# A change to a kernel

A Trainium2 kernel in raw Bass. Each change is traced through the code before it is run; then its result is given, and at the end why.

## The inputs

From the reference program:

~~~python
D_MODEL = 1024
BATCH = 1
SEQ = 256
DEPTH = 2
N_MIXERS = 2
D_PLE = 256
D_FF = 2816
GLA_HEADS = 4
GLA_DK = D_MODEL // 2 // GLA_HEADS
GLA_DV = D_MODEL // GLA_HEADS
GLA_KEY = GLA_HEADS * GLA_DK
GLA_VAL = GLA_HEADS * GLA_DV
GLA_GATE_RANK = 16
GLA_TAU = 16.0
GLA_CHUNK = 64
GLA_IN = 2 * GLA_KEY + 2 * GLA_VAL + GLA_GATE_RANK
LRU_WIDTH = (D_MODEL * 3) // 2
LRU_BLOCKS = 6
LRU_BLOCK_DIM = LRU_WIDTH // LRU_BLOCKS
LRU_CONV = 4
LRU_C = 8.0
DN_ALPHA = (2.0 * DEPTH) ** 0.25
DN_BETA = (8.0 * DEPTH) ** -0.25
LN_EPS = 1e-5
N_GLA = (DEPTH + 1) // 2
N_LRU = DEPTH // 2
kernel_name = "hybrid_gla_rglru_macaron_deepnorm"
_drawn_inputs = setup_inputs
def setup_inputs(seed: int = 0) -> dict:
    key = jax.random.key(seed)
    ks = jax.random.split(key, 24)
    f32 = jnp.float32
    def nrm(k, shape, scale):
        return jax.random.normal(k, shape, f32) * scale
    a0 = jax.random.uniform(ks[19], (N_LRU, LRU_WIDTH), f32, 0.9, 0.999) ** (1.0 / LRU_C)
    lru_lambda = jnp.log(a0) - jnp.log1p(-a0)
    return {
        "x": nrm(ks[0], (BATCH, SEQ, D_MODEL), 1.0),
        "p": nrm(ks[1], (DEPTH, BATCH, SEQ, D_PLE), 1.0),
        "ln_g": 1.0 + nrm(ks[2], (DEPTH, 3, D_MODEL), 0.02),
        "ln_b": nrm(ks[3], (DEPTH, 3, D_MODEL), 0.02),
        "ffn_w_in": nrm(ks[4], (DEPTH, 2, D_MODEL, 2 * D_FF), D_MODEL ** -0.5),
        "ffn_w_out": nrm(ks[5], (DEPTH, 2, D_FF, D_MODEL), DN_BETA * D_FF ** -0.5),
        "gla_w_in": nrm(ks[6], (N_GLA, D_MODEL, GLA_IN), D_MODEL ** -0.5),
        "gla_w_gate_up": nrm(ks[7], (N_GLA, GLA_GATE_RANK, GLA_KEY), GLA_GATE_RANK ** -0.5),
        "gla_b_gate": nrm(ks[8], (N_GLA, GLA_KEY), 0.1),
        "gla_norm_g": 1.0 + nrm(ks[9], (N_GLA, GLA_DV), 0.02),
        "gla_w_out": nrm(ks[10], (N_GLA, GLA_VAL, D_MODEL), DN_BETA * GLA_VAL ** -0.5),
        "lru_w_in": nrm(ks[11], (N_LRU, D_MODEL, 2 * LRU_WIDTH), D_MODEL ** -0.5),
        "lru_conv_w": nrm(ks[12], (N_LRU, LRU_CONV, LRU_WIDTH), LRU_CONV ** -0.5),
        "lru_conv_b": nrm(ks[13], (N_LRU, LRU_WIDTH), 0.02),
        "lru_w_a": nrm(ks[14], (N_LRU, LRU_BLOCKS, LRU_BLOCK_DIM, LRU_BLOCK_DIM), LRU_BLOCK_DIM ** -0.5),
        "lru_b_a": nrm(ks[15], (N_LRU, LRU_BLOCKS, LRU_BLOCK_DIM), 0.02),
        "lru_w_i": nrm(ks[16], (N_LRU, LRU_BLOCKS, LRU_BLOCK_DIM, LRU_BLOCK_DIM), LRU_BLOCK_DIM ** -0.5),
        "lru_b_i": nrm(ks[17], (N_LRU, LRU_BLOCKS, LRU_BLOCK_DIM), 0.02),
        "lru_lambda": lru_lambda,
        "lru_w_out": nrm(ks[18], (N_LRU, LRU_WIDTH, D_MODEL), DN_BETA * LRU_WIDTH ** -0.5),
        "ple_w_gate": nrm(ks[20], (DEPTH, D_MODEL, D_MODEL), D_MODEL ** -0.5),
        "ple_b_gate": nrm(ks[21], (DEPTH, D_MODEL), 0.02),
        "ple_w_proj": nrm(ks[22], (DEPTH, D_PLE, D_MODEL), DN_BETA * D_PLE ** -0.5),
    }
def setup_inputs(seed=0):
    import zlib
    import numpy as np
    out = dict(_drawn_inputs(seed))
    spreads = {}
    factors = {'gla_w_gate_up': 2.98,
     'gla_b_gate': 7.034,
     'gla_norm_g': 26.401,
     'lru_conv_b': 3.261,
     'lru_b_a': 64.0,
     'lru_b_i': 56.319,
     'ple_b_gate': 8.0}
    for name, (base, spread) in spreads.items():
        noise = np.random.default_rng([zlib.crc32(name.encode()), seed]).standard_normal(out[name].shape)
        drawn = base * np.exp(spread * noise) if base else spread * noise
        out[name] = __import__('jax').numpy.asarray(drawn.astype(out[name].dtype))
    for name, factor in factors.items():
        out[name] = (out[name] * factor).astype(out[name].dtype)
    return out
~~~

## The kernel

This version passes the check below. Parts that the changes do not touch are left out, as marked.

~~~python
from contextlib import ExitStack
import numpy as np
import concourse.bass as bass
from concourse import mybir
F32 = mybir.dt.float32
F32R = mybir.dt.float32r
U8 = mybir.dt.uint8
ALU = mybir.AluOpType
ACT = mybir.ActivationFunctionType
P = 128
T = 256
TT = T // P
D = 1024
KD = D // P
HALF = 512
HT = HALF // P
F = 2816
KF = F // P
CHUNKS = F // (HALF // 2)
DP = 256
HEADS = 4
DV = 256
LC = 64
LEVELS = 6
LRU_GROUPS = 3
LT = 4 * LRU_GROUPS
CONV = 4
UNITS = 4
RING = 4
CONV_STEPS = CONV - 1
ALPHA = 4.0 ** 0.25
EPS = 1e-5
TAU = 16.0
LRU_C = 8.0
FFN_IN = 2 * CHUNKS
FFN_OUT = 2 * KF // UNITS
FFN = FFN_IN + FFN_OUT
GLA_OUT = 2 * KD // UNITS
GLA = 1 + 12 + GLA_OUT
LRU_OUT = 2 * LT // UNITS
LRU = 5 * LRU_GROUPS + LRU_OUT
CONV_AT = [0, 4, 9]
GELU_AT = [2, 7, 12]
GATES_AT = [6, 11, 14]
PLE = 5
SIZES = [FFN, GLA, FFN, PLE, FFN, LRU, FFN, PLE]
BASES = [sum(SIZES[:i]) for i in range(len(SIZES))]
PIECES = sum(SIZES)
C_BGATE = 0
C_NORMG = C_BGATE + HEADS
C_CONVW = C_NORMG + DV
C_CONVB = C_CONVW + LT * CONV
C_BA = C_CONVB + LT
C_BI = C_BA + LT
C_LAM = C_BI + LT
C_IDENT = C_LAM + LT
C_ALL = C_IDENT + P
def build(nc, stream, x_rows_d, xT_d, pT_d, row_params_d, params_d, masks_d, out, phases=8):
    ctx = ExitStack()
    with ctx:
        arena_at = nc.sbuf_base
        arena_at += -arena_at % 32
        KB = 1024
        ctx.enter_context(nc.sbuf_tensor("arena", [P, 196 * KB // 4], F32))
        def at(name, kb, shape, dt=F32):
            return nc.alloc_sbuf_tensor_at(name, [P] + shape, dt, offset=arena_at + kb * KB)
        def sb(name, shape, dt=F32):
            return ctx.enter_context(nc.sbuf_tensor(name, [P] + shape, dt))
        def sem(name):
            return ctx.enter_context(nc.semaphore(name))
# ... lines 71 to 102 left out
        qhat = at("qhat", 28, [HEADS * T])
        o_rows = at("o_rows", 8, [TT, D])
        gelu_T = at("gelu_T", 44, [4, T])
        xc_T = at("xc_T", 48, [4, T])
        xc_hi = at("xc_hi", 66, [4, T], F32R)
        xc_lo = at("xc_lo", 70, [4, T], F32R)
        r_T = at("r_T", 76, [4, T])
        i_T = at("i_T", 80, [4, T])
        a_T = at("a_T", 8, [4, T])
        m_T = at("m_T", 12, [4, T])
        small_in = sb("small_in", [C_ALL])
# ... lines 114 to 123 left out
        ps = ctx.enter_context(nc.psum_tensor("ps", [P, 8, HALF], F32))
# ... lines 125 to 129 left out
        hi_ready, lo_ready, piece_used = map(sem, ["hi_ready", "lo_ready", "piece_used"])
# ... lines 131 to 134 left out
        half_done, tile_done, stats_ready, rstd_ready, x_half_ready, xT_psum = map(
            sem, ["half_done", "tile_done", "stats_ready", "rstd_ready", "x_half_ready", "xT_psum"])
# ... lines 137 to 143 left out
             "qk_ready", "s_psum", "s_taken", "reset_set", "khat_ready", "khat_psum", "khat_copied",
             "qhat_ready", "kv_psum", "state_ready", "o_psum", "ms_ready", "o_rstd_ready", "o_ready",
             "oT_psum", "oT_hi", "oT_lo"])
        (lam_exp, c_ready, conv_init, conv_ready, xc_hi_ready, xc_lo_ready, gelu_ready,
         r_ready, i_ready, la_ready, a_ready, th_ready, a2_ready, m2_ready, m_ready, ix_ready,
         h_ready, y_ready, y_hi, y_lo) = map(sem, [
             "lam_exp", "c_ready", "conv_init", "conv_ready", "xc_hi_ready", "xc_lo_ready",
             "gelu_ready", "r_ready", "i_ready", "la_ready", "a_ready", "th_ready", "a2_ready",
             "m2_ready", "m_ready", "ix_ready", "h_ready", "y_ready", "y_hi", "y_lo"])
        (gate_tile_done, gate_ready, sig_ready) = map(sem, ["gate_tile_done", "gate_ready", "sig_ready"])
# ... lines 154 to 156 left out
        KINDS = ["ffn", "gla", "ffn", "ple", "ffn", "lru", "ffn", "ple"][:phases]
        n_pieces = BASES[phases] if phases < len(SIZES) else PIECES
        FFN_OF = {0: 0, 2: 1, 4: 2, 6: 3}
        LN_OF = {0: 0, 1: 1, 2: 2, 4: 3, 5: 4, 6: 5}
        PLE_OF = {3: 0, 7: 1}
        FIRST_OF = {2: 0, 4: 1, 5: 2, 6: 3}
        def f32(ap):
            return ap.bitcast(F32)
        def tok(t):
            return slice(t * P, (t + 1) * P)
        def half(h):
            return slice(h * HALF, (h + 1) * HALF)
        block = ctx.enter_context(nc.Block())
        @block.sync
        def _(sp):
            for h in range(2):
                sp.dma_start(xT_in[:, HT * h:HT * (h + 1)], xT_d[:, HT * h:HT * (h + 1)]
                             ).then_inc(xT_second_landed if h else xT_landed, 16)
                if h == 0:
                    for u in range(UNITS):
# ... lines 177 to 196 left out
        def _(pe):
            def piece_ready(n):
                pe.wait_ge(lo_ready, n + 1)
            def x_ready(i, t, h):
                pe.wait_ge(xT_lo_ready, 4 * i + 2 * t + h + 1)
# ... lines 202 to 213 left out
            def row_unit(slot, u, bank, k, t, x_hi, x_lo, first, last):
                o = ps[:, bank, :]
                xh, xl = x_hi[:, k, tok(t)], x_lo[:, k, tok(t)]
                pe.matmul(o, xh, w_hi[:, slot, u, :], start=first, stop=False)
                pe.matmul(o, xh, w_lo[:, slot, u, :], start=False, stop=False)
                return pe.matmul(o, xl, w_hi[:, slot, u, :], start=False, stop=last)
            def feature_chunk(n, bank, x_hi=xT_hi, x_lo=xT_lo):
                for j in range(2):
                    piece_ready(n + j)
                    mm = feature_units((n + j) % RING, UNITS * j, range(UNITS), bank, x_hi, x_lo, j == 0, j == 1)
                    mm.then_inc(piece_used, 1)
# ... lines 225 to 247 left out
            def first_chunk(i, n):
                if i == 0:
                    for j in range(2):
                        pe.wait_ge(xT_lo_ready, 2 * (j + 1))
                        for u in range(UNITS):
                            if j == 0 and u < UNITS - 1:
                                pe.wait_ge(first_lo, u + 1)
                            else:
                                piece_ready(n + j)
                            mm = feature_units(j, UNITS * j + u, [u], 0, xT_hi, xT_lo, j == 0, j == 1)
                        mm.then_inc(piece_used, 1)
                    return
                first_tiles(i, n, 4, first_psum)
                for t in range(TT):
                    pe.wait_ge(first_copied, 2 * FIRST_OF[i] + t + 1)
                    for m in range(HT):
                        mm = pe.transpose(ps[:, m // 2, (m % 2) * T + t * P:(m % 2) * T + (t + 1) * P],
                                          first_rows[:, t, m * P:(m + 1) * P], ident)
                mm.then_inc(first_turned, 1)
            def out_proj(ln, n0, K, wait_k):
                units = 2 * K
                late = units - 2 * UNITS
                for q in range(late):
                    h, k = divmod(q, K)
                    n = n0 + q // UNITS
                    if q % UNITS == 0:
                        piece_ready(n)
                    if h == 0:
                        wait_k(k)
                    for t in range(TT):
                        mm = row_unit(n % RING, q % UNITS, 4 + 2 * h + t, k, t, hT_hi, hT_lo, k == 0, k == K - 1)
                    if q % UNITS == UNITS - 1:
                        mm.then_inc(piece_used, 1)
                    elif q == K - 1:
                        mm.then_inc(half_done, 1)
                for t in range(TT):
                    for q in range(late, units):
                        h, k = divmod(q, K)
                        n = n0 + q // UNITS
                        if q % UNITS == 0:
                            piece_ready(n)
                        mm = row_unit(n % RING, q % UNITS, 4 + 2 * h + t, k, t, hT_hi, hT_lo, k == 0, k == K - 1)
                        if t == 1 and q % UNITS == UNITS - 1:
                            mm.then_inc(piece_used, 1)
                    if t == 0:
                        mm.then_inc(tile_done, 1)
            def ffn(i):
                f, n = FFN_OF[i], BASES[i]
                first_chunk(i, n)
                with pe.Fori(0, (CHUNKS - 1) // 2) as it:
                    for j in range(2):
                        pe.wait_ge(hidden_ready, 2 * it + (CHUNKS * f + j))
                        for jj in range(2):
                            m = 2 + 2 * j + jj
                            pe.wait_ge(lo_ready, 4 * it + (n + m + 1))
                            mm = feature_units((n + m) % RING, UNITS * jj, range(UNITS), 2 * ((1 + j) % 2), xT_hi,
                                               xT_lo, jj == 0, jj == 1)
                            mm.then_inc(piece_used, 1)
                def wait_k(k):
                    if k == 0:
                        pe.wait_ge(hidden_lo, CHUNKS * f + CHUNKS - 1)
                    if k == KF - 2:
                        pe.wait_ge(hidden_lo, CHUNKS * f + CHUNKS)
                out_proj(LN_OF[i], n + FFN_IN, KF, wait_k)
            def ple(i):
                l, n = PLE_OF[i], BASES[i]
                first_tiles(i, n, 4, gate_tile_done)
                piece_ready(n + 2)
                pe.wait_ge(pT_lo_ready, l + 1)
                for c, banks in ((0, (6, 7)), (1, (1, 3))):
                    for t in range(TT):
                        for k in range(2):
                            mm = row_unit((n + 2) % RING, 2 * c + k, banks[t], k, t, pT_hi, pT_lo, k == 0, k == 1)
                mm.then_inc(piece_used, 1)
                for t in range(TT):
                    for j in range(2):
                        piece_ready(n + 3 + j)
                        for u in range(UNITS):
                            mm = row_unit((n + 3 + j) % RING, u, 2 * t, UNITS * j + u, t, xT_hi, xT_lo,
                                          j == 0 and u == 0, j == 1 and u == UNITS - 1)
                        if t == 1:
                            mm.then_inc(piece_used, 1)
                    if t == 0:
                        mm.then_inc(gate_tile_done, 1)
            def gla(i):
# ... lines 333 to 433 left out
                def wait_k(k):
                    if k == 0:
                        pe.wait_ge(oT_lo, 4)
                out_proj(ln, n + 13, KD, wait_k)
            def lru(i):
                n, ln = BASES[i], LN_OF[i]
                for g in range(LRU_GROUPS):
                    m = n + 5 * g
                    if g == 0:
                        first_chunk(i, m)
                    else:
                        pe.wait_ge(conv_ready, CONV_STEPS * g)
                        feature_chunk(m, 0)
                    if g:
                        pe.wait_ge(gelu_ready, g)
                    feature_chunk(m + 2, 2)
                    piece_ready(m + 4)
                    pe.wait_ge(xc_lo_ready, g + 1)
                    if g:
                        pe.wait_ge(i_ready, 4 * g)
                    slot = (m + 4) % RING
                    for b in range(2):
                        for gate in range(2):
                            for k in range(2):
                                for mt in range(2):
                                    o = ps[:, 4 + 2 * gate + b, mt * T:(mt + 1) * T]
                                    wh, wl = (w[:, slot, 2 * b + gate, k * T + mt * P:k * T + (mt + 1) * P]
                                              for w in (w_hi, w_lo))
                                    pe.matmul(o, wh, xc_hi[:, 2 * b + k], start=k == 0 and mt == 0, stop=False,
                                              skip_group_check=True)
                                    pe.matmul(o, wh, xc_lo[:, 2 * b + k], start=False, stop=False,
                                              skip_group_check=True)
                                    mm = pe.matmul(o, wl, xc_hi[:, 2 * b + k], start=False, stop=k == 1,
                                                   skip_group_check=True)
                    mm.then_inc(piece_used, 1)
                def wait_k(k):
                    if k == 0:
                        pe.wait_ge(i_ready, LT)
                    if k % 4 == 0:
                        pe.wait_ge(y_lo, k // 4 + 1)
                out_proj(ln, n + 5 * LRU_GROUPS, LT, wait_k)
# ... lines 475 to 478 left out
        def _(act):
# ... lines 480 to 486 left out
            def split_to(m):
                while issued[0] <= min(m, n_pieces - 1):
                    n = issued[0]
                    split_one(n % RING, 16 * (n // RING + (n % RING > 0)), n - RING + 1 if n >= RING else None)
                    issued[0] += 1
            def chain(ins):
                links[0] += 1
                ins.then_inc(act_chain, 1)
                act.wait_ge(act_chain, links[0])
# ... lines 496 to 503 left out
            def out_split(i, n0, K):
                last = n0 + 2 * K // UNITS - 1
                split_to(last + 3)
                x_parts(i)
            def first_copy(i, n, between):
                if i:
                    act.wait_ge(first_psum, FIRST_OF[i] + 1)
                    act.activation(first_rows[:, 0], ps[:, 4, :], ACT.Copy).then_inc(first_copied, 1)
                    between()
                    act.wait_ge(piece_used, n + 2)
                    act.activation(first_rows[:, 1], ps[:, 5, :], ACT.Copy).then_inc(first_copied, 1)
# ... lines 515 to 536 left out
                        def split(m):
                            split_one((n + m) % RING, 16 * it + 16 * ((n + m) // RING + ((n + m) % RING > 0)), 4 * it + (n + m - 3))
# ... lines 539 to 548 left out
            def ple(i):
                l, n = PLE_OF[i], BASES[i]
                split_to(n + 3)
                for c in range(2):
                    for t in range(TT):
                        act.wait_ge(gate_ready, 4 * l + 2 * c + t + 1)
                        act.activation(ple_gate[:, c, t], ple_gate[:, c, t], ACT.Sigmoid).then_inc(sig_ready, 1)
                        if c == 0:
                            split_to(n + 4 + 2 * t)
                x_parts(i)
            def gla(i):
                n, ln = BASES[i], LN_OF[i]
                S = lambda m: split_to(n + m)
# ... lines 562 to 624 left out
                for t, bank in ((0, 4), (1, 0)):
                    for h in range(2):
                        act.wait_ge(oT_psum, 2 * t + h + 1)
                        act.activation(hT_hi[:, HT * h:HT * (h + 1), tok(t)],
                                       ps[:, bank + h, :].rearrange("p (j n) -> p j n", n=P), ACT.Copy).then_inc(oT_hi, 1)
                out_split(i, n + 13, KD)
            def lru(i):
                n, ln = BASES[i], LN_OF[i]
                for g in range(LRU_GROUPS):
                    S = lambda m: split_to(n + 5 * g + m)
                    S(2)
                    if g == 0:
                        first_copy(i, n, lambda: S(3))
                        act.wait_ge(first_turned, FIRST_OF[i] + 1)
                    else:
                        S(3)
                        act.wait_ge(piece_used, n + 5 * g + 2)
                    if g:
                        act.wait_ge(ix_ready, g)
                    for j in range(4):
                        ch = 4 * g + j
                        w = C_CONVW + ch * CONV + CONV - 1
                        act.activation(xc_T[:, j], ps[:, j // 2, (j % 2) * T:(j % 2 + 1) * T], ACT.Identity,
                                       scale=small_in[:, w:w + 1], bias=small_in[:, C_CONVB + ch:C_CONVB + ch + 1]
                                       ).then_inc(conv_init, 1)
                    S(4)
                    act.wait_ge(conv_ready, CONV_STEPS * (g + 1))
                    if g:
                        act.wait_ge(piece_used, n + 5 * g)
                    act.activation(xc_hi[:], xc_T[:], ACT.Copy).then_inc(xc_hi_ready, 1)
                    S(5)
                    act.wait_ge(piece_used, n + 5 * g + 4)
                    if g:
                        act.wait_ge(y_ready, g)
                    act.activation(gelu_T[:].rearrange("p a b -> p (a b)"), ps[:, 2:4, :].rearrange("p a b -> p (a b)"),
                                   ACT.Gelu_apprx_tanh).then_inc(gelu_ready, 1)
                    S(6)
                    act.wait_ge(piece_used, n + 5 * g + 5)
                    if g:
                        act.wait_ge(y_hi, g)
                        act.wait_ge(y_lo, g)
                    for gate, dst, done, bias in ((0, r_T, r_ready, C_BA), (1, i_T, i_ready, C_BI)):
                        for j in range(4):
                            act.activation(dst[:, j], ps[:, 4 + 2 * gate + j // 2, (j % 2) * T:(j % 2 + 1) * T], ACT.Sigmoid,
                                           bias=small_in[:, bias + 4 * g + j:bias + 4 * g + j + 1]).then_inc(done, 1)
                    S(7)
                    act.wait_ge(la_ready, 4 * (g + 1))
                    act.activation(a_T[:], r_T[:], ACT.Exp).then_inc(a_ready, 1)
                    act.activation(m_T[:], r_T[:], ACT.Tanh).then_inc(th_ready, 1)
                    act.wait_ge(a_ready, g + 1)
                    act.wait_ge(th_ready, g + 1)
                    act.activation(r_T[:], a_T[:], ACT.Square).then_inc(a2_ready, 1)
                    act.wait_ge(m2_ready, g + 1)
                    act.activation(m_T[:], m_T[:], ACT.Sqrt).then_inc(m_ready, 1)
                    S(8)
                    act.wait_ge(y_ready, g + 1)
                    act.activation(hT_hi[:, 4 * g:4 * (g + 1)], i_T[:], ACT.Copy).then_inc(y_hi, 1)
                out_split(i, n + 5 * LRU_GROUPS, LT)
            act.wait_ge(xT_landed, 16)
            act.activation(xT_hi[:, 0:HT], xT_in[:, 0:HT], ACT.Copy).then_inc(xT_hi_ready, 2)
            for u in range(UNITS):
                act.wait_ge(unit_landed[u], 16)
# ... lines 687 to 697 left out
        def _(dve):
# ... lines 699 to 703 left out
            def split_to(m):
                while issued[0] <= min(m, n_pieces - 1):
                    split_one(issued[0] % RING, issued[0] + 1)
                    issued[0] += 1
            def chain(ins):
                links[0] += 1
                ins.then_inc(dve_chain, 1)
                dve.wait_ge(dve_chain, links[0])
            def add_residual(t, h, coef):
                chain(dve.scalar_tensor_tensor(out=u_rows[:, t, half(h)], in0=ps[:, 4 + 2 * h + t, :], scalar=coef,
                                               in1=x_rows[:, t, half(h)], op0=ALU.mult, op1=ALU.add))
                chain(dve.bn_stats(stats[:, t, h], u_rows[:, t, half(h)]))
# ... lines 716 to 721 left out
            def out_norm(i, n0, K, coef):
                ln = LN_OF[i]
                last = n0 + 2 * K // UNITS - 1
                split_to(n0 + (K - 1) // UNITS + 3)
                if K % UNITS:
                    dve.wait_ge(half_done, ln // 3 * 2 + (ln % 3) // 2 + 1)
                else:
                    dve.wait_ge(piece_used, n0 + K // UNITS)
                for t in range(TT):
                    add_residual(t, 0, coef)
                split_to(last + 2)
                dve.wait_ge(row_params_landed, 16 * (i + 1))
                for t in range(TT):
                    if t == 0:
                        dve.wait_ge(tile_done, ln + 1)
                    else:
                        dve.wait_ge(piece_used, last + 1)
                    add_residual(t, 1, coef)
                    dve.bn_aggr(mean_var[:, t], stats[:, t].rearrange("p a b -> p (a b)")).then_inc(stats_ready, 1)
                    if t == 1:
                        x_low(i, 0)
                        split_to(last + 3)
                    dve.wait_ge(stats_ready, 2 * ln + t + 1)
                    chain(dve.scalar_tensor_tensor(out=u_rows[:, t], in0=u_rows[:, t], scalar=mean_var[:, t, 0:1],
                                                   in1=row_params[:, 0], op0=ALU.subtract, op1=ALU.mult))
                    dve.wait_ge(rstd_ready, 2 * ln + t + 1)
                    for h in range(2):
                        dve.scalar_tensor_tensor(out=x_rows[:, t, half(h)], in0=u_rows[:, t, half(h)],
                                                 scalar=rstd[:, t, 1:2], in1=row_params[:, 1, half(h)],
                                                 op0=ALU.mult, op1=ALU.add).then_inc(x_half_ready, 1)
                x_low(i, 1)
# ... lines 753 to 773 left out
                        def split(m):
                            split_one((n + m) % RING, 4 * it + (n + m + 1))
# ... lines 776 to 781 left out
            def ple(i):
                l, n = PLE_OF[i], BASES[i]
                split_to(n + 3)
                dve.wait_ge(row_params_landed, 16 * (i + 1))
                def biased(c, t):
                    if t == 0:
                        dve.wait_ge(gate_tile_done, 2 * l + c + 1)
                    else:
                        dve.wait_ge(piece_used, n + 2 + 3 * c)
                    dve.tensor_tensor(ple_gate[:, c, t], ps[:, 2 * t if c else 4 + t, :], row_params[:, 0, half(c)], ALU.add
                                      ).then_inc(gate_ready, 1)
                def add(c, t):
                    dve.wait_ge(sig_ready, 4 * l + 2 * c + t + 1)
                    chain(dve.tensor_tensor(ple_gate[:, c, t], ple_gate[:, c, t], ps[:, 2 * t + 1 if c else 6 + t, :], ALU.mult))
                    return dve.tensor_tensor(x_rows[:, t, half(c)], x_rows[:, t, half(c)], ple_gate[:, c, t], ALU.add)
                biased(0, 0)
                split_to(n + 4)
                biased(0, 1)
                dve.wait_ge(piece_used, n + 3)
                chain(add(0, 0))
                chain(add(0, 1))
                split_to(n + 6)
                biased(1, 0)
                add(1, 0).then_inc(x_half_ready, 2)
                biased(1, 1)
                add(1, 1).then_inc(x_half_ready, 2)
                x_low(i, 0)
                x_low(i, 1)
            def gla(i):
                n, ln = BASES[i], LN_OF[i]
                S = lambda m: split_to(n + m)
# ... lines 813 to 891 left out
                for t, bank in ((0, 4), (1, 0)):
                    for h in range(2):
                        dve.wait_ge(oT_hi, 2 * t + h + 1)
                        dst = (slice(None), slice(HT * h, HT * (h + 1)), tok(t))
                        dve.tensor_tensor(hT_lo[dst], ps[:, bank + h, :].rearrange("p (j n) -> p j n", n=P),
                                          f32(hT_hi[dst]), ALU.subtract).then_inc(oT_lo, 1)
                out_norm(i, n + 13, KD, 1.0 / ALPHA)
            def lru(i):
                n, ln = BASES[i], LN_OF[i]
                for g in range(LRU_GROUPS):
                    S = lambda m: split_to(n + 5 * g + m)
                    S(3)
                    dve.wait_ge(conv_init, 4 * (g + 1))
                    for back in range(1, CONV):
                        for j in range(4):
                            w = C_CONVW + (4 * g + j) * CONV + CONV - 1 - back
                            ins = dve.scalar_tensor_tensor(out=xc_T[:, j, back:], in0=ps[:, j // 2, (j % 2) * T:(j % 2 + 1) * T - back],
                                                           scalar=small_in[:, w:w + 1], in1=xc_T[:, j, back:],
                                                           op0=ALU.mult, op1=ALU.add)
                            if j < 3:
                                chain(ins)
                        ins.then_inc(conv_ready, 1)
                        dve.wait_ge(conv_ready, CONV_STEPS * g + back)
                    S(4)
                    dve.wait_ge(xc_hi_ready, g + 1)
                    dve.tensor_tensor(xc_lo[:], xc_T[:], f32(xc_hi[:]), ALU.subtract).then_inc(xc_lo_ready, 1)
                    S(7)
                    dve.wait_ge(r_ready, 4 * (g + 1))
                    if g == 0:
                        dve.wait_ge(c_ready, 1)
                    for j in range(4):
                        dve.tensor_scalar(r_T[:, j], r_T[:, j], lru_c[:, 4 * g + j:4 * g + j + 1], None, ALU.mult
                                          ).then_inc(la_ready, 1)
                    dve.wait_ge(i_ready, 4 * (g + 1))
                    chain(dve.tensor_tensor(i_T[:], i_T[:], xc_T[:], ALU.mult))
                    dve.wait_ge(a2_ready, g + 1)
                    chain(dve.scalar_tensor_tensor(out=m_T[:], in0=r_T[:], scalar=1.0, in1=m_T[:], op0=ALU.add, op1=ALU.mult))
                    dve.tensor_scalar(m_T[:], m_T[:], -1.0, 0.0, ALU.mult, ALU.max).then_inc(m2_ready, 1)
                    S(8)
                    dve.wait_ge(m_ready, g + 1)
                    dve.tensor_tensor(i_T[:], i_T[:], m_T[:], ALU.mult).then_inc(ix_ready, 1)
                    dve.wait_ge(ix_ready, g + 1)
                    for j in range(4):
                        dve.tensor_tensor_scan(r_T[:, j], a_T[:, j], i_T[:, j], 0.0, ALU.mult, ALU.add).then_inc(h_ready, 1)
                    dve.wait_ge(h_ready, 4 * (g + 1))
                    dve.wait_ge(gelu_ready, g + 1)
                    dve.tensor_tensor(i_T[:], r_T[:], gelu_T[:], ALU.mult).then_inc(y_ready, 1)
                    dve.wait_ge(y_hi, g + 1)
                    dve.tensor_tensor(hT_lo[:, 4 * g:4 * (g + 1)], i_T[:], f32(hT_hi[:, 4 * g:4 * (g + 1)]), ALU.subtract
                                      ).then_inc(y_lo, 1)
                out_norm(i, n + 5 * LRU_GROUPS, LT, 1.0 / ALPHA)
            dve.wait_ge(xT_hi_ready, 2)
            dve.tensor_tensor(xT_lo[:, 0:HT], xT_in[:, 0:HT], f32(xT_hi[:, 0:HT]), ALU.subtract).then_inc(xT_lo_ready, 2)
            for u in range(UNITS):
                if u < UNITS - 1:
# ... lines 947 to 973 left out
        def _(pool):
            links = [0]
            def chain(ins):
                links[0] += 1
                ins.then_inc(pool_chain, 1)
                pool.wait_ge(pool_chain, links[0])
            def load_rows(i):
                if i < len(KINDS):
                    if i:
                        pool.wait_ge(x_half_ready, 4 * i)
                    pool.dma_start(row_params[:].rearrange("p a b -> p (a b)"), row_params_d[i].partition_broadcast(P)
                                   ).then_inc(row_params_landed, 16)
            def inverse_root(dst, src, scale, eps):
                width = dst.shape[-1]
                chain(pool.tensor_scalar(dst, src, scale, eps, ALU.mult, ALU.add))
                return pool.tensor_tensor(dst, dst, expo[:, 0:width], ALU.pow)
            def norm(i):
                ln = LN_OF[i]
                for t in range(TT):
                    pool.wait_ge(stats_ready, 2 * ln + t + 1)
                    inverse_root(rstd[:, t, 1:2], mean_var[:, t, 1:2], 1.0, EPS / ALPHA ** 2).then_inc(rstd_ready, 1)
                load_rows(i + 1)
            def gla(i):
# ... lines 997 to 1021 left out
                for t in range(TT):
                    pool.wait_ge(ms_ready, HEADS * (t + 1))
                    inverse_root(o_rstd[:, t], o_ms[:, t], 1.0 / DV, EPS).then_inc(o_rstd_ready, 1)
                norm(i)
            def ple(i):
                if PLE_OF[i] == 0:
                    pool.wait_ge(pT_lo_ready, 1)
                    pool.dma_start(pT[:], pT_d[1]).then_inc(pT_landed, 16)
                load_rows(i + 1)
            pool.dma_start(small_in[:], params_d).then_inc(params_landed, 16)
            pool.dma_start(mask_in[:], masks_d).then_inc(masks_landed, 16)
            pool.dma_start(x_rows[:], x_rows_d).then_inc(x_landed, 16)
            pool.dma_start(pT[:], pT_d[0]).then_inc(pT_landed, 16)
            load_rows(0)
            chain(pool.memset(expo[:], -0.5))
            for i, kind in enumerate(KINDS):
                if kind in ("ffn", "lru"):
                    norm(i)
                else:
                    {"gla": gla, "ple": ple}[kind](i)
def level_masks():
    s, t = np.meshgrid(np.arange(P), np.arange(P), indexing="ij")
    out = []
    for l in range(LEVELS):
        size = LC >> l
        out.append((s // size == t // size) & (s % size < size // 2) & (t % size >= size // 2))
    out.append(s == t)
    return np.stack(out, 1).astype(np.float32)
def pack(x, p, ln_g, ln_b, ffn_w_in, ffn_w_out, gla_w_in, gla_w_gate_up, gla_b_gate, gla_norm_g, gla_w_out,
# ... lines 1051 to 1053 left out
    def chunks(w):
        return [w[k * P:(k + 1) * P, c * HALF:(c + 1) * HALF]
                for c in range(w.shape[1] // HALF) for k in range(w.shape[0] // P)]
    def ffn(layer, which):
        w = ffn_w_in[layer, which]
        q = HALF // 2
        paired = np.concatenate([w[:, o + q * c:o + q * (c + 1)] for c in range(CHUNKS) for o in (0, F)], 1)
        return chunks(paired) + chunks(ffn_w_out[layer, which])
# ... lines 1062 to 1074 left out
    def lru():
        w = lru_w_in[0]
        width = w.shape[1] // 2
        units = []
        for g in range(LRU_GROUPS):
            cols = slice(g * HALF, (g + 1) * HALF)
            units += chunks(w[:, :width][:, cols]) + chunks(w[:, width:][:, cols])
            for b in (2 * g, 2 * g + 1):
                for m in (lru_w_a, lru_w_i):
                    units.append(np.concatenate([m[0, b, :P], m[0, b, P:]], 1))
        return units + chunks(lru_w_out[0])
    def ple(layer):
        gate, proj = chunks(ple_w_gate[layer]), chunks(ple_w_proj[layer])
        return gate[:KD] + proj + gate[KD:]
    units = ffn(0, 0) + gla() + ffn(0, 1) + ple(0) + ffn(1, 0) + lru() + ffn(1, 1) + ple(1)
# ... lines 1090 to 1093 left out
    def column(v):
        return np.asarray(v).reshape(-1, P).T
# ... lines 1096 to 1112 left out
def kernel(**inputs):
# ... lines 1114 to 1117 left out
    args = [nc.dram_tensor(k, v.shape, mybir.dt.from_np(v.dtype), kind="ExternalInput").ap() for k, v in arrays.items()]
    out = nc.dram_tensor("out", [T, D], F32, kind="ExternalOutput").ap()
# ... lines 1120 to 1123 left out
~~~

## The check

Each version is built for the chip and then run in the instruction-level simulator with its race detector on. The run must end, and the outputs must be finite and agree with the reference within bounds. A version can fail by a data race, a semaphore race, a deadlock, NaN or inf, wrong values, a read of memory that it has not written, or a refusal by the build. The simulator fills memory that was never written with NaN and refuses most reads of bytes that still belong to an earlier tile.

## Change 1, to the kernel above

~~~diff
--- before.py
+++ after.py
@@ -103,7 +103,7 @@
         qhat = at("qhat", 28, [HEADS * T])
         o_rows = at("o_rows", 8, [TT, D])
         gelu_T = at("gelu_T", 44, [4, T])
-        xc_T = at("xc_T", 48, [4, T])
+        xc_T = [at("xc_T0", 48, [4, T]), at("xc_T1", 190, [4, T])]
         xc_hi = at("xc_hi", 66, [4, T], F32R)
         xc_lo = at("xc_lo", 70, [4, T], F32R)
         r_T = at("r_T", 76, [4, T])
@@ -144,10 +144,10 @@
              "qk_ready", "s_psum", "s_taken", "reset_set", "khat_ready", "khat_psum", "khat_copied",
              "qhat_ready", "kv_psum", "state_ready", "o_psum", "ms_ready", "o_rstd_ready", "o_ready",
              "oT_psum", "oT_hi", "oT_lo"])
-        (lam_exp, c_ready, conv_init, conv_ready, xc_hi_ready, xc_lo_ready, gelu_ready,
+        (lam_exp, c_ready, conv_init, xc_taken, conv_ready, xc_hi_ready, xc_lo_ready, gelu_ready,
          r_ready, i_ready, la_ready, a_ready, th_ready, a2_ready, m2_ready, m_ready, ix_ready,
          h_ready, y_ready, y_hi, y_lo) = map(sem, [
-             "lam_exp", "c_ready", "conv_init", "conv_ready", "xc_hi_ready", "xc_lo_ready",
+             "lam_exp", "c_ready", "conv_init", "xc_taken", "conv_ready", "xc_hi_ready", "xc_lo_ready",
              "gelu_ready", "r_ready", "i_ready", "la_ready", "a_ready", "th_ready", "a2_ready",
              "m2_ready", "m_ready", "ix_ready", "h_ready", "y_ready", "y_hi", "y_lo"])
         (gate_tile_done, gate_ready, sig_ready) = map(sem, ["gate_tile_done", "gate_ready", "sig_ready"])
@@ -166,6 +166,11 @@
             return slice(t * P, (t + 1) * P)
         def half(h):
             return slice(h * HALF, (h + 1) * HALF)
+        def unit_of(K, q):
+            if K != LT:
+                return divmod(q, K)
+            early = LT - UNITS
+            return divmod(q, early) if q < 2 * early else ((q - 2 * early) // UNITS, early + q % UNITS)
         block = ctx.enter_context(nc.Block())
         @block.sync
         def _(sp):
@@ -268,7 +273,7 @@
                 units = 2 * K
                 late = units - 2 * UNITS
                 for q in range(late):
-                    h, k = divmod(q, K)
+                    h, k = unit_of(K, q)
                     n = n0 + q // UNITS
                     if q % UNITS == 0:
                         piece_ready(n)
@@ -278,19 +283,20 @@
                         mm = row_unit(n % RING, q % UNITS, 4 + 2 * h + t, k, t, hT_hi, hT_lo, k == 0, k == K - 1)
                     if q % UNITS == UNITS - 1:
                         mm.then_inc(piece_used, 1)
-                    elif q == K - 1:
+                    elif q == K - 1 and K != LT:
                         mm.then_inc(half_done, 1)
                 for t in range(TT):
                     for q in range(late, units):
-                        h, k = divmod(q, K)
+                        h, k = unit_of(K, q)
                         n = n0 + q // UNITS
                         if q % UNITS == 0:
                             piece_ready(n)
+                            wait_k(k)
                         mm = row_unit(n % RING, q % UNITS, 4 + 2 * h + t, k, t, hT_hi, hT_lo, k == 0, k == K - 1)
                         if t == 1 and q % UNITS == UNITS - 1:
                             mm.then_inc(piece_used, 1)
-                    if t == 0:
-                        mm.then_inc(tile_done, 1)
+                        elif t == 0 and (q == units - 1 or K == LT and q % UNITS == UNITS - 1):
+                            mm.then_inc(tile_done, 1)
             def ffn(i):
                 f, n = FFN_OF[i], BASES[i]
                 first_chunk(i, n)
@@ -437,21 +443,13 @@
                 out_proj(ln, n + 13, KD, wait_k)
             def lru(i):
                 n, ln = BASES[i], LN_OF[i]
-                for g in range(LRU_GROUPS):
-                    m = n + 5 * g
-                    if g == 0:
-                        first_chunk(i, m)
-                    else:
-                        pe.wait_ge(conv_ready, CONV_STEPS * g)
-                        feature_chunk(m, 0)
-                    if g:
-                        pe.wait_ge(gelu_ready, g)
-                    feature_chunk(m + 2, 2)
-                    piece_ready(m + 4)
+                def gates(g):
+                    m = n + GATES_AT[g]
+                    piece_ready(m)
                     pe.wait_ge(xc_lo_ready, g + 1)
                     if g:
                         pe.wait_ge(i_ready, 4 * g)
-                    slot = (m + 4) % RING
+                    slot = m % RING
                     for b in range(2):
                         for gate in range(2):
                             for k in range(2):
@@ -466,6 +464,15 @@
                                     mm = pe.matmul(o, wl, xc_hi[:, 2 * b + k], start=False, stop=k == 1,
                                                    skip_group_check=True)
                     mm.then_inc(piece_used, 1)
+                first_chunk(i, n + CONV_AT[0])
+                for g in range(LRU_GROUPS):
+                    if g:
+                        pe.wait_ge(gelu_ready, g)
+                    feature_chunk(n + GELU_AT[g], 2)
+                    if g + 1 < LRU_GROUPS:
+                        pe.wait_ge(conv_ready, CONV_STEPS * (g + 1))
+                        feature_chunk(n + CONV_AT[g + 1], 0)
+                    gates(g)
                 def wait_k(k):
                     if k == 0:
                         pe.wait_ge(i_ready, LT)
@@ -630,36 +637,33 @@
                 out_split(i, n + 13, KD)
             def lru(i):
                 n, ln = BASES[i], LN_OF[i]
-                for g in range(LRU_GROUPS):
-                    S = lambda m: split_to(n + 5 * g + m)
-                    S(2)
+                S = lambda m: split_to(n + m)
+                def conv_first(g):
                     if g == 0:
-                        first_copy(i, n, lambda: S(3))
                         act.wait_ge(first_turned, FIRST_OF[i] + 1)
                     else:
-                        S(3)
-                        act.wait_ge(piece_used, n + 5 * g + 2)
-                    if g:
-                        act.wait_ge(ix_ready, g)
+                        act.wait_ge(piece_used, n + CONV_AT[g] + 2)
+                    if g >= 2:
+                        act.wait_ge(xc_taken, g - 1)
                     for j in range(4):
                         ch = 4 * g + j
                         w = C_CONVW + ch * CONV + CONV - 1
-                        act.activation(xc_T[:, j], ps[:, j // 2, (j % 2) * T:(j % 2 + 1) * T], ACT.Identity,
+                        act.activation(xc_T[g % 2][:, j], ps[:, j // 2, (j % 2) * T:(j % 2 + 1) * T], ACT.Identity,
                                        scale=small_in[:, w:w + 1], bias=small_in[:, C_CONVB + ch:C_CONVB + ch + 1]
                                        ).then_inc(conv_init, 1)
-                    S(4)
+                def xc_high(g):
                     act.wait_ge(conv_ready, CONV_STEPS * (g + 1))
                     if g:
-                        act.wait_ge(piece_used, n + 5 * g)
-                    act.activation(xc_hi[:], xc_T[:], ACT.Copy).then_inc(xc_hi_ready, 1)
-                    S(5)
-                    act.wait_ge(piece_used, n + 5 * g + 4)
+                        act.wait_ge(piece_used, n + GATES_AT[g - 1] + 1)
+                    act.activation(xc_hi[:], xc_T[g % 2][:], ACT.Copy).then_inc(xc_hi_ready, 1)
+                def gelu(g):
+                    act.wait_ge(piece_used, n + GELU_AT[g] + 2)
                     if g:
                         act.wait_ge(y_ready, g)
                     act.activation(gelu_T[:].rearrange("p a b -> p (a b)"), ps[:, 2:4, :].rearrange("p a b -> p (a b)"),
                                    ACT.Gelu_apprx_tanh).then_inc(gelu_ready, 1)
-                    S(6)
-                    act.wait_ge(piece_used, n + 5 * g + 5)
+                def sigmoids(g):
+                    act.wait_ge(piece_used, n + GATES_AT[g] + 1)
                     if g:
                         act.wait_ge(y_hi, g)
                         act.wait_ge(y_lo, g)
@@ -667,18 +671,48 @@
                         for j in range(4):
                             act.activation(dst[:, j], ps[:, 4 + 2 * gate + j // 2, (j % 2) * T:(j % 2 + 1) * T], ACT.Sigmoid,
                                            bias=small_in[:, bias + 4 * g + j:bias + 4 * g + j + 1]).then_inc(done, 1)
-                    S(7)
+                def exp_tanh(g):
                     act.wait_ge(la_ready, 4 * (g + 1))
                     act.activation(a_T[:], r_T[:], ACT.Exp).then_inc(a_ready, 1)
                     act.activation(m_T[:], r_T[:], ACT.Tanh).then_inc(th_ready, 1)
-                    act.wait_ge(a_ready, g + 1)
-                    act.wait_ge(th_ready, g + 1)
-                    act.activation(r_T[:], a_T[:], ACT.Square).then_inc(a2_ready, 1)
+                def root(g):
                     act.wait_ge(m2_ready, g + 1)
                     act.activation(m_T[:], m_T[:], ACT.Sqrt).then_inc(m_ready, 1)
-                    S(8)
+                def y_high(g):
                     act.wait_ge(y_ready, g + 1)
                     act.activation(hT_hi[:, 4 * g:4 * (g + 1)], i_T[:], ACT.Copy).then_inc(y_hi, 1)
+                S(2)
+                first_copy(i, n, lambda: S(3))
+                conv_first(0)
+                S(5)
+                xc_high(0)
+                S(6)
+                gelu(0)
+                S(8)
+                conv_first(1)
+                S(9)
+                for g in range(LRU_GROUPS - 1):
+                    m = 5 * g
+                    sigmoids(g)
+                    S(m + 10)
+                    xc_high(g + 1)
+                    exp_tanh(g)
+                    S(m + 11)
+                    root(g)
+                    S(m + 12)
+                    y_high(g)
+                    gelu(g + 1)
+                    S(m + 13)
+                    if g + 2 < LRU_GROUPS:
+                        conv_first(g + 2)
+                    S(min(m + 14, 18))
+                g = LRU_GROUPS - 1
+                S(18)
+                sigmoids(g)
+                exp_tanh(g)
+                root(g)
+                S(19)
+                y_high(g)
                 out_split(i, n + 5 * LRU_GROUPS, LT)
             act.wait_ge(xT_landed, 16)
             act.activation(xT_hi[:, 0:HT], xT_in[:, 0:HT], ACT.Copy).then_inc(xT_hi_ready, 2)
@@ -723,17 +757,26 @@
                 ln = LN_OF[i]
                 last = n0 + 2 * K // UNITS - 1
                 split_to(n0 + (K - 1) // UNITS + 3)
-                if K % UNITS:
+                if K == LT:
+                    pass
+                elif K % UNITS:
                     dve.wait_ge(half_done, ln // 3 * 2 + (ln % 3) // 2 + 1)
                 else:
                     dve.wait_ge(piece_used, n0 + K // UNITS)
-                for t in range(TT):
-                    add_residual(t, 0, coef)
+                if K != LT:
+                    for t in range(TT):
+                        add_residual(t, 0, coef)
                 split_to(last + 2)
                 dve.wait_ge(row_params_landed, 16 * (i + 1))
                 for t in range(TT):
+                    if K == LT:
+                        if t == 0:
+                            dve.wait_ge(tile_done, ln + 1)
+                        else:
+                            dve.wait_ge(piece_used, last)
+                        add_residual(t, 0, coef)
                     if t == 0:
-                        dve.wait_ge(tile_done, ln + 1)
+                        dve.wait_ge(tile_done, ln + 1 + (i >= 5))
                     else:
                         dve.wait_ge(piece_used, last + 1)
                     add_residual(t, 1, coef)
@@ -898,37 +941,38 @@
                 out_norm(i, n + 13, KD, 1.0 / ALPHA)
             def lru(i):
                 n, ln = BASES[i], LN_OF[i]
-                for g in range(LRU_GROUPS):
-                    S = lambda m: split_to(n + 5 * g + m)
-                    S(3)
+                S = lambda m: split_to(n + m)
+                def taps(g):
                     dve.wait_ge(conv_init, 4 * (g + 1))
+                    xc = xc_T[g % 2]
                     for back in range(1, CONV):
                         for j in range(4):
                             w = C_CONVW + (4 * g + j) * CONV + CONV - 1 - back
-                            ins = dve.scalar_tensor_tensor(out=xc_T[:, j, back:], in0=ps[:, j // 2, (j % 2) * T:(j % 2 + 1) * T - back],
-                                                           scalar=small_in[:, w:w + 1], in1=xc_T[:, j, back:],
+                            ins = dve.scalar_tensor_tensor(out=xc[:, j, back:], in0=ps[:, j // 2, (j % 2) * T:(j % 2 + 1) * T - back],
+                                                           scalar=small_in[:, w:w + 1], in1=xc[:, j, back:],
                                                            op0=ALU.mult, op1=ALU.add)
                             if j < 3:
                                 chain(ins)
                         ins.then_inc(conv_ready, 1)
                         dve.wait_ge(conv_ready, CONV_STEPS * g + back)
-                    S(4)
+                def xc_low(g):
                     dve.wait_ge(xc_hi_ready, g + 1)
-                    dve.tensor_tensor(xc_lo[:], xc_T[:], f32(xc_hi[:]), ALU.subtract).then_inc(xc_lo_ready, 1)
-                    S(7)
+                    dve.tensor_tensor(xc_lo[:], xc_T[g % 2][:], f32(xc_hi[:]), ALU.subtract).then_inc(xc_lo_ready, 1)
+                def log_a(g):
                     dve.wait_ge(r_ready, 4 * (g + 1))
                     if g == 0:
                         dve.wait_ge(c_ready, 1)
                     for j in range(4):
                         dve.tensor_scalar(r_T[:, j], r_T[:, j], lru_c[:, 4 * g + j:4 * g + j + 1], None, ALU.mult
                                           ).then_inc(la_ready, 1)
-                    dve.wait_ge(i_ready, 4 * (g + 1))
-                    chain(dve.tensor_tensor(i_T[:], i_T[:], xc_T[:], ALU.mult))
+                def keep(g):
+                    dve.wait_ge(th_ready, g + 1)
                     dve.wait_ge(a2_ready, g + 1)
                     chain(dve.scalar_tensor_tensor(out=m_T[:], in0=r_T[:], scalar=1.0, in1=m_T[:], op0=ALU.add, op1=ALU.mult))
                     dve.tensor_scalar(m_T[:], m_T[:], -1.0, 0.0, ALU.mult, ALU.max).then_inc(m2_ready, 1)
-                    S(8)
+                def recurrence(g):
                     dve.wait_ge(m_ready, g + 1)
+                    dve.wait_ge(xc_taken, g + 1)
                     dve.tensor_tensor(i_T[:], i_T[:], m_T[:], ALU.mult).then_inc(ix_ready, 1)
                     dve.wait_ge(ix_ready, g + 1)
                     for j in range(4):
@@ -936,9 +980,38 @@
                     dve.wait_ge(h_ready, 4 * (g + 1))
                     dve.wait_ge(gelu_ready, g + 1)
                     dve.tensor_tensor(i_T[:], r_T[:], gelu_T[:], ALU.mult).then_inc(y_ready, 1)
+                def y_low(g):
                     dve.wait_ge(y_hi, g + 1)
                     dve.tensor_tensor(hT_lo[:, 4 * g:4 * (g + 1)], i_T[:], f32(hT_hi[:, 4 * g:4 * (g + 1)]), ALU.subtract
                                       ).then_inc(y_lo, 1)
+                S(3)
+                taps(0)
+                S(5)
+                xc_low(0)
+                S(8)
+                taps(1)
+                S(9)
+                for g in range(LRU_GROUPS - 1):
+                    m = 5 * g
+                    log_a(g)
+                    S(m + 10)
+                    xc_low(g + 1)
+                    keep(g)
+                    S(m + 11)
+                    recurrence(g)
+                    S(m + 12)
+                    y_low(g)
+                    S(m + 13)
+                    if g + 2 < LRU_GROUPS:
+                        taps(g + 2)
+                    S(min(m + 14, 18))
+                g = LRU_GROUPS - 1
+                S(18)
+                log_a(g)
+                keep(g)
+                recurrence(g)
+                S(19)
+                y_low(g)
                 out_norm(i, n + 5 * LRU_GROUPS, LT, 1.0 / ALPHA)
             dve.wait_ge(xT_hi_ready, 2)
             dve.tensor_tensor(xT_lo[:, 0:HT], xT_in[:, 0:HT], f32(xT_hi[:, 0:HT]), ALU.subtract).then_inc(xT_lo_ready, 2)
@@ -1023,6 +1096,14 @@
                     pool.wait_ge(ms_ready, HEADS * (t + 1))
                     inverse_root(o_rstd[:, t], o_ms[:, t], 1.0 / DV, EPS).then_inc(o_rstd_ready, 1)
                 norm(i)
+            def lru(i):
+                for g in range(LRU_GROUPS):
+                    pool.wait_ge(i_ready, 4 * (g + 1))
+                    pool.tensor_tensor(i_T[:], i_T[:], xc_T[g % 2][:], ALU.mult).then_inc(xc_taken, 1)
+                    pool.wait_ge(a_ready, g + 1)
+                    pool.wait_ge(th_ready, g + 1)
+                    pool.tensor_tensor(r_T[:], a_T[:], a_T[:], ALU.mult).then_inc(a2_ready, 1)
+                norm(i)
             def ple(i):
                 if PLE_OF[i] == 0:
                     pool.wait_ge(pT_lo_ready, 1)
@@ -1035,10 +1116,7 @@
             load_rows(0)
             chain(pool.memset(expo[:], -0.5))
             for i, kind in enumerate(KINDS):
-                if kind in ("ffn", "lru"):
-                    norm(i)
-                else:
-                    {"gla": gla, "ple": ple}[kind](i)
+                {"ffn": norm, "gla": gla, "lru": lru, "ple": ple}[kind](i)
 def level_masks():
     s, t = np.meshgrid(np.arange(P), np.arange(P), indexing="ij")
     out = []
@@ -1076,13 +1154,17 @@
         w = lru_w_in[0]
         width = w.shape[1] // 2
         units = []
+        at = {}
         for g in range(LRU_GROUPS):
             cols = slice(g * HALF, (g + 1) * HALF)
-            units += chunks(w[:, :width][:, cols]) + chunks(w[:, width:][:, cols])
-            for b in (2 * g, 2 * g + 1):
-                for m in (lru_w_a, lru_w_i):
-                    units.append(np.concatenate([m[0, b, :P], m[0, b, P:]], 1))
-        return units + chunks(lru_w_out[0])
+            at[CONV_AT[g]] = chunks(w[:, :width][:, cols])
+            at[GELU_AT[g]] = chunks(w[:, width:][:, cols])
+            at[GATES_AT[g]] = [np.concatenate([m[0, b, :P], m[0, b, P:]], 1)
+                               for b in (2 * g, 2 * g + 1) for m in (lru_w_a, lru_w_i)]
+        for m in sorted(at):
+            units += at[m]
+        o, early = chunks(lru_w_out[0]), LT - UNITS
+        return units + o[:early] + o[LT:LT + early] + o[early:LT] + o[LT + early:]
     def ple(layer):
         gate, proj = chunks(ple_w_gate[layer]), chunks(ple_w_proj[layer])
         return gate[:KD] + proj + gate[KD:]
~~~

### Trace

1. The hunks in order:
- `xc_T` becomes two 4 KiB buffers, at 48 and 190 KiB.
- The semaphore `xc_taken` is added.
- `unit_of` gives a new unit order when K == LT.
- `out_proj` gets that order, `wait_k` in the late loop, `half_done` withheld for LT, and two `tile_done` increments for LT.
- PE `lru` is reordered: gelu(g), conv(g+1), gates(g).
- ACT `lru` is split into stages; Square is removed.
- DVE `out_norm` moves the LT half-0 residuals and changes the `tile_done` count.
- DVE `lru` is split into stages; the i_T·xc_T product is removed.
- Pool gets `lru`, with the product and the square.
- `pack` reorders the LRU units.

2. Does xc_T1 fit? 4·256·4 = 4096 bytes, so it spans 190 to 194 KiB of the 196 KiB arena. No space is added. Other tenants of those bytes are in left-out lines 71 to 102; nothing printed places a live tensor there. `conv_first` writes all four j rows of 256 columns before any tap or copy reads them, so no bytes are read unwritten.

3. Does piece order match the PE? `CONV_AT` gives 0, 4, 9; `GELU_AT` 2, 7, 12; `GATES_AT` 6, 11, 14. The PE consumes 0-1, 2-3, 4-5, 6, 7-8, 9-10, 11, 12-13, 14. This is increasing and complete. `for m in sorted(at)` emits units in that order, with two pieces (8 units) per conv or gelu entry and one (4 units) per gates entry. Each `piece_used` target agrees: conv n+CONV_AT+2, gelu n+GELU_AT+2, gates n+GATES_AT+1.

4. Can the ring of 4 deadlock? ACT needs piece m−4 used before splitting m.
- Start: S(5) needs pieces 0, 1 (conv 0). S(6) needs 2. `gelu(0)` needs 2 and 3, whose lo parts DVE has made by the end of S(3). S(8) needs 3 and 4; piece 4 needs `conv_ready` 3 from `taps(0)` and its lo from DVE S(5), both ahead of DVE S(8). S(9) needs 5. `sigmoids(0)` needs gates piece 6, whose lo is in DVE S(8) after `xc_low(0)`.
- g=0: S(10) needs 6. `xc_high(1)` needs `conv_ready` 6, from `taps(1)`, already issued on DVE. `exp_tanh(0)` needs `la_ready` 4, issued before DVE S(10). S(11) needs 7, which needs `gelu_ready` 1. `root(0)` needs `keep(0)`, and S(12) needs 8. `y_high(0)` needs `recurrence(0)`, which needs `gelu_ready` 1 and `m_ready` 1. S(13) needs 9, with lo from DVE S(9). `conv_first(2)` needs 10, with lo from S(10).
- g=1: S(15) needs 11; gates 1 need `xc_lo_ready` 2 and `i_ready` 4, both earlier. S(16) and S(17) need 12 and 13 after `gelu_ready` 2. S(18) needs 14, which needs `xc_lo_ready` 3, made by `xc_low(2)` right after DVE S(15).
- Tail: S(19) needs piece 15, the first output piece, which waits `i_ready` 12 and `y_lo` 1. `sigmoids(2)` precedes S(19). The last pieces wait `y_lo` 3 from `y_low(2)`; ACT reaches `y_high(2)` after S(19) without needing those. No cycle.

5. Is Pool reached in time? `load_rows(5)` waits `x_half_ready` 20, produced by block 4's DVE. Pool then waits `i_ready` 4, `a_ready` 1 and `th_ready` 1. DVE `keep(0)` waits `a2_ready` 1, and ACT Exp/Tanh wait only for `log_a`. `norm(5)` follows, and its `stats_ready` comes after the recurrences. Program order holds on Pool.

6. Is the Pool product ordered? `i_T` is written by ACT, completed by `i_ready` 4(g+1). `xc_T` is complete because `i_ready` follows gates, which follow `xc_lo_ready` and the taps. DVE's next touch of `i_T` has `dve.wait_ge(xc_taken, g + 1)`. ACT's next write waits `y_hi` and `y_lo`. The operands are fp32 SBUF on Pool, and the Trainium skill bars Pool from PSUM.

7. Is the Pool square ordered? It overwrites `r_T`, read by Exp and Tanh; Pool waits both `a_ready` and `th_ready`. DVE reads `r_T` after `a2_ready` and `m_T` after `th_ready`. The next Exp writing `a_T` waits `la_ready` of the next group. `log_a(g+1)` follows the completed `h_ready` wait, which follows `a2_ready`, so Pool's read of `a_T` is finished too. The two Pool instructions of a group touch different bytes, so the skill's warning about consecutive Pool instructions across Q7 cores has no dependent pair here; the next product is separated by `i_ready`.

8. Is reuse of `xc_T[0]` by group 2 safe? The readers of group 0 after the taps are `xc_high(0)`, `xc_low(0)` and the Pool product. `act.wait_ge(xc_taken, g - 1)` is 1 for g=2, covering Pool. The other two are covered because ACT had waited for gates 0's `piece_used`, after `xc_lo_ready` 1, itself after `xc_hi_ready` 1. `xc_T[1]` is written once. This replaces the removed `ix_ready` wait.

9. Single-buffered `xc_hi`, `xc_lo`, `gelu_T`: `xc_high(g)` waits for gates g−1. `xc_low(g)` waits for that `xc_high`. `gelu(g)` waits `y_ready` g, after the product reading the old `gelu_T`. Recurrence(1) needs `gelu_ready` 2, issued in iteration 0. All close.

10. PSUM banks during the groups: conv uses 0-1, and the PE waits `conv_ready` 3(g+1) before conv g+1, which follows ACT's initial reads. Gelu uses 2-3, guarded by `gelu_ready`. Gates use 4-7, guarded by `i_ready` 4g; sigmoids write r then i on one queue, and the Trainium skill calls ACT strict FIFO. Output matmuls into 4-7 wait `i_ready` 12. No bank is shared concurrently.

11. Output units, K=12, early=8, late=16. q=0..7 give h=0, k=0..7; q=8..15 give h=1, k=0..7; q=16..19 give h=0, k=8..11; q=20..23 give h=1, k=8..11. `o[:8] + o[12:20] + o[8:12] + o[20:24]` is the same order. `start` at k=0 and `stop` at k=11 hold per bank. Banks 4+2h+t separate the four open groups, so no `first_mm` clears another's bits. The waits cover y: k=0, 4 in the early loop, and k=8 at q=16 in the late one.

12. Other K values: for K=22 the late calls are `wait_k(14)` and `wait_k(18)`, which do nothing; for K=8, `wait_k(0)` repeats `oT_lo` 4. `half_done` still fires at q=21. K=12 never used it, since q=11 took the `piece_used` branch.

13. Could `tile_done` be off by one? One increment for ln 0..3 makes 4. The LRU adds two: 5 after q=19 (bank 4) and 6 after q=23 (bank 6). DVE waits ln+1 = 5, then ln+1+1 = 6. Block 6 has ln=5 and waits 7, the next total; block 4 has ln=3 and waits 4. For t=1, `piece_used` last covers q=16..19 (bank 5) and last+1 covers bank 7. DVE reads bank 4 while the PE writes 6, 5 or 7.

14. `split_to(last + 2)` before the LT residuals needs pieces n+17 and n+18 used, which need `i_ready` 12 and only `y_lo` 2. ACT's last+3 needs n+19, which the PE finishes without any residual. No cycle. `stats` halves are both written and chained before `bn_aggr`.

15. Nothing disagrees. The riskiest new access is ACT's write of group 2 into `xc_T[0]` against Pool's read, closed by `act.wait_ge(xc_taken, g - 1)`. The remaining doubt is the unseen tenant of 190 to 194 KiB. The forecast is a pass.

Verdict before the run: it passes the check (chance of passing: 83 in 100).

### Result

The version passed the check.

## Why change 1 passed

A near version deadlocked:

~~~text
DeadlockException: Deadlock detected!
simulate(): machine quiescent with 12 timeline(s) still parked — deadlock:
  Core 0: ACT waits for PE, PE waits for ACT.
  The program has branches, so an instruction said to be still to come may never run.
  Core 0: ACT is stuck at I-5111 (Activation, kernel.py:493): piece_used (Sem114) is 136 and must be >= 137. PE I-3554 (Matmult, kernel.py:224) would add 1, but comes 24 instructions after I-3530, where PE is stuck; 27 more instructions would add to it.
[cut]
~~~

From that version to this one:

~~~diff
--- before.py
+++ after.py
@@ -706,5 +706,5 @@
                     if g + 2 < LRU_GROUPS:
                         conv_first(g + 2)
-                    S(m + 14)
+                    S(min(m + 14, 18))
                 g = LRU_GROUPS - 1
                 S(18)
@@ -1005,5 +1005,5 @@
                     if g + 2 < LRU_GROUPS:
                         taps(g + 2)
-                    S(m + 14)
+                    S(min(m + 14, 18))
                 g = LRU_GROUPS - 1
                 S(18)
~~~

It holds because of the order of piece splits against the last sigmoids. A split of piece p at or past RING passes `n - RING + 1 if n >= RING else None` to `split_one`. Its body is left out, but the message shows ACT waiting on `piece_used`, so p needs p−3 pieces used.

Block 5 starts at `BASES[5]` = 33+17+33+5+33 = 121. In the g=1 trip m is 5, so the near version's `S(m + 14)` is S(19), piece 140. That waits for `piece_used` 137, the number in the message. The value 136 means pieces n to n+14 are used; the next, n+15, is the first output piece. Its `wait_k(0)` waits `i_ready` for LT = 12. The last four increments come from `sigmoids(2)`, which ACT issues only after that split. PE is likely stuck at that wait: the piece is 4·2·3 = 24 matmuls, as many as the message counts to the increment.

`S(min(m + 14, 18))` stops at piece n+18, which needs only gates piece n+14. Piece n+19 is split after `root(2)`. The DVE clamp matters too: with ACT's alone (not run), DVE would likely wait for piece n+19's high part before `log_a(2)`, while ACT's `exp_tanh(2)` waits for that. The rule comes from the code; the message confirms it.

On a chip. No chip run of this version is shown, and a pass in the simulator leaves that open.

The trace in hindsight. Step 4 decided it: "`sigmoids(2)` precedes S(19)" is the order that the near version broke, and its ring counts recompute. Step 8's "`xc_T[1]` is written once" is false: group 1 alone writes it, but with four initial activations and twelve in-place taps; the reuse argument stands. Step 15 ranked the `xc_T[0]` reuse as riskiest; the near run shows the clamp of the splits was at least as fragile. Step 2 and step 15 left open the tenant of 190 to 194 KiB, on left-out lines; the pass settles that for the simulator only. Step 4 also rests on the left-out `split_one`, whose wait the message supports.

To carry over. When a change reorders work around a ring of weight pieces, take each split on every engine, find the piece whose use frees its slot, and check that what this use waits for is issued before the split, above all in the last loop trip.
